# A change to a kernel

A Trainium2 kernel in raw Bass. Each change is traced through the code before it is run; then its result is given, and at the end why.

## The inputs

From the reference program:

~~~python
D_MODEL = 1024
BATCH = 1
SEQ = 512
DEPTH = 1
RET_HEADS = 4
RET_DK = 128
RET_DV = 256
RET_CHUNK = 128
ROPE_BASE = 10000.0
ATT_PATTERNS = ((128, 1), (512, 4), (2048, 16))
ATT_GROUPS = 3
ATT_HEADS_PER_GROUP = 4
ATT_HEADS = ATT_GROUPS * ATT_HEADS_PER_GROUP
ATT_DH = 128
ATT_QBLOCK = 128
REL_BUCKETS = 32
REL_MAX_EXACT = REL_BUCKETS // 2
REL_MAX_DIST = 2048
N_EXPERTS = 32
TOP_K = 4
D_EXPERT = D_MODEL
SWIGLU_LIMIT = 7.0
SWIGLU_ALPHA = 1.702
MOE_BLOCK = 128
EPS = 1e-6
GN_EPS = 1e-5
RET_QK_W = RET_HEADS * RET_DK
RET_V_W = RET_HEADS * RET_DV
ATT_W = ATT_HEADS * ATT_DH
ATT_OUT_W = ATT_HEADS_PER_GROUP * ATT_DH
IN_SPLITS = (RET_QK_W, RET_QK_W, RET_V_W, RET_V_W, ATT_W, ATT_W, ATT_W, D_MODEL, D_MODEL)
IN_W = 9728
MIX_WIDTH = D_MODEL
DA_HEADS = 4
DA_QK_DIM = 64
DA_V_DIM = 2 * DA_QK_DIM
DA_WIDTH = DA_HEADS * DA_V_DIM
GLA_HEADS = 4
GLA_V_DIM = 64
GLA_K_DIM = GLA_V_DIM // 2
GLA_WIDTH = GLA_HEADS * GLA_V_DIM
GLA_GATE_RANK = 16
GLA_GATE_NORM = 16.0
def setup_inputs(seed=0):
    out = dict(first_inputs(seed))
    for name, value in second_inputs(seed + 1).items():
        if name != "x":
            out[name + "_2"] = value
    for name, value in third_inputs(seed + 2).items():
        if name != "x":
            out[name + "_3"] = value
    return out
def setup_inputs(seed=0):
    import zlib
    import numpy as np
    out = dict(_drawn_inputs(seed))
    spreads = {}
    factors = {'b_mlp1': 5.074,
     'b_mlp2': 5.02,
     'rwkv_k_k_3': 6.966,
     'rwkv_ln_w_3': 8.0,
     'rwkv_ln_b_3': 8.0,
     'norm_final_3': 2.692}
    for name, (base, spread) in spreads.items():
        noise = np.random.default_rng([zlib.crc32(name.encode()), seed]).standard_normal(out[name].shape)
        drawn = base * np.exp(spread * noise) if base else spread * noise
        out[name] = jnp.asarray(drawn.astype(out[name].dtype))
    for name, factor in factors.items():
        out[name] = (out[name] * factor).astype(out[name].dtype)
    return out
~~~

## The kernel

This version passes the check below. Parts that the changes do not touch are left out, as marked.

~~~python
import math
from contextlib import ExitStack
from dataclasses import dataclass
from typing import Callable
import numpy as np
import concourse.bass as bass
from concourse import mybir
F32 = mybir.dt.float32
F32R = mybir.dt.float32r
I32 = mybir.dt.int32
ALU = mybir.AluOpType
ACT = mybir.ActivationFunctionType
AX = mybir.AxisListType.X
P = 128
D = 1024
S = 512
NT = S // P
# ... lines 18 to 23 left out
EXPERTS = 32
TOPK = 4
CAP = 128
# ... lines 27 to 54 left out
class Kit:
    def __init__(self, nc, ctx, A, out, stream):
# ... lines 57 to 59 left out
        self.hT = self.sb(ctx, "hT", [P, KD, S])
        self.ident = self.sb(ctx, "identity", [P, P])
        self.ones = self.sb(ctx, "ones", [P, P])
        self.ps = ctx.enter_context(nc.psum_tensor("psum", [P, 8, 512], F32))
        self.landed = [self.sem(f"slot{i}_landed") for i in range(RING)]
# ... lines 65 to 75 left out
        self.loads, self.loads_n = self.sem("loads"), 0
# ... lines 77 to 79 left out
    def sb(self, ctx, name, shape, dt=F32):
        return ctx.enter_context(self.nc.sbuf_tensor(name, shape, dt))
    def sem(self, name):
        sem = self.ctx.enter_context(self.nc.semaphore(name))
# ... lines 84 to 100 left out
    def load(self, eng, dst, src, **kw):
        eng.dma_start(dst, src, **kw).then_inc(self.loads, 16)
# ... lines 103 to 114 left out
    def slot(self, n, width=512):
# ... lines 116 to 136 left out
def linear(K, stage, kind, src, per_unit, act=None, dve=None, act_runs_ahead=2):
# ... lines 138 to 202 left out
class SplitAhead:
    def __init__(self, K, n):
        self.K, self.nc = K, K.nc
# ... lines 206 to 228 left out
    def make_low(self, po, n, place):
        raw, high, low = self.views(n, place)
        po.wait_ge(self.K.rounded, self.number(n, place))
        self.nc.gpsimd.tensor_tensor(low, raw, high.bitcast(F32), ALU.subtract).then_inc(self.K.split, 1)
# ... lines 233 to 238 left out
class SplitWeights(SplitAhead):
    def __init__(self, K, stage, last=None):
# ... lines 241 to 259 left out
    def used(self, ins, place):
# ... lines 261 to 288 left out
def linear_split(K, stage, kind, src, per_unit, act=None, dve=None, act_runs_ahead=2, paired=True, tiles=None,
                 after=None, guests=(), lead=None, parts=None, hold=False):
# ... lines 291 to 412 left out
        def scalar(sc, follow=None):
# ... lines 414 to 424 left out
        def vector(ve, follow=None):
# ... lines 426 to 468 left out
        self.K, self.vectors, self.at, r = K, vectors, {}, 0
# ... lines 470 to 481 left out
        K, r = self.K, self.n
# ... lines 483 to 487 left out
class Norm:
    def __init__(self, K, name, ctx, scale, shift, dst=None, pair=None, xn=None, junk=None):
        self.K, self.nc, self.scale, self.shift, self.dst, self.pair = K, K.nc, scale, shift, dst, pair
# ... lines 491 to 508 left out
    def dve_normed(self, ve):
# ... lines 510 to 513 left out
        nc.vector.tensor_scalar(ss[:, 0, :], ss[:, 0, :], 1.0 / D, EPS, ALU.mult, ALU.add).then_inc(self.var, 1)
# ... lines 515 to 528 left out
        bias = self.shift[:, k:k + 1] if self.shift is not None else 0.0
# ... lines 530 to 568 left out
class Modulation:
    def __init__(self, K, stage, ctx, c_cols, bias_cols, bias, gates, mods, gains, vector, sections, chunk, part_banks,
                 total_banks):
        self.K, self.nc, self.c, self.bias_cols, self.bias = K, K.nc, c_cols, bias_cols, bias
# ... lines 573 to 593 left out
    def act_begin(self, sc):
        self.nc.scalar.activation(self.cv, self.c, ACT.Sigmoid).then_inc(self.sig_done, 1)
    def dve_constants(self, ve):
        K, nc = self.K, self.nc
# ... lines 598 to 610 left out
        K, ahead = self.K, len(self.part_banks)
# ... lines 612 to 633 left out
    def dve_section(self, ve, i):
        K, nc, out, s = self.K, self.nc, self.total(i), self.sections[i]
# ... lines 636 to 642 left out
        nc.vector.tensor_tensor(self.diag[:, :, :], out.rearrange("p (k q) -> p k q", q=P),
                                K.ident[:, :].unsqueeze(1).to_broadcast([P, 4, P]), ALU.mult).then_inc(self.evac, 1)
# ... lines 645 to 648 left out
        bias = lambda sec: self.bias_cols[:, KD * (2 * i + sec % 3):KD * (2 * i + sec % 3) + KD]
# ... lines 650 to 658 left out
def enter(K, C, M, norm):
# ... lines 660 to 662 left out
    with nc.Block() as block:
        @block.sync
        def _(sp):
# ... lines 666 to 670 left out
            sp.nop().then_inc(norm.x_ready, 2 * NT)
# ... lines 672 to 689 left out
        def _(pe):
            pe.wait_ge(K.loads, K.loads_n)
# ... lines 692 to 713 left out
class Final:
    def __init__(self, K, name, ctx, gain):
        self.K, self.nc, self.gain = K, K.nc, gain
# ... lines 717 to 747 left out
    def dve_var(self, ve, t):
# ... lines 749 to 752 left out
        self.nc.vector.tensor_scalar(ss[:, t, 0:1], ss[:, t, 0:1], 1.0 / D, EPS, ALU.mult, ALU.add).then_inc(self.var, 1)
# ... lines 754 to 759 left out
def leave_and_enter(K, gain, C, key, C3, rows, dst, pair, xn, gb, bias, lam, M):
# ... lines 761 to 766 left out
    with ExitStack() as ctx:
# ... lines 768 to 770 left out
        with nc.Block() as block:
# ... lines 772 to 781 left out
            def _(sc):
# ... lines 783 to 797 left out
                for t in (1, 3):
                    nc.scalar.activation(K.x[:, t, :], N.xn[:, t, :], ACT.Copy, scale=r1[:, t:t + 1]).then_inc(residual, 1)
# ... lines 800 to 805 left out
            def _(ve):
# ... lines 807 to 814 left out
                nc.vector.tensor_scalar(s1[:, :], s1[:, :], 1.0 / D, EPS, ALU.mult, ALU.add).then_inc(var, 1)
# ... lines 816 to 821 left out
                nc.vector.tensor_scalar(s2[:, :], s2[:, :], 1.0 / D, EPS, ALU.mult, ALU.add).then_inc(var2, 1)
# ... lines 823 to 849 left out
def add_residual(K, stage, src, per_unit, gate=None, norm=None, final=None, guests=(), lead=None, parts=None):
    nc = K.nc
    tiles, after = K.sem(f"{stage}_tiles"), norm or final
# ... lines 853 to 904 left out
def retention(K, pair, retpair, spare, name, rel, hot, jobs):
# ... lines 906 to 912 left out
    with ExitStack() as ctx:
# ... lines 914 to 926 left out
        bias = BiasTables(K, name, ctx, rel, hot, jobs, AG * AH, 2,
                          [K.hT[:, a:a + 3, :].rearrange("p a n -> p (a n)") for a in (5, 2)])
        ps = K.ps
        with nc.Block() as block:
# ... lines 931 to 940 left out
            def _(pe):
# ... lines 942 to 955 left out
                for h in range(RH):
# ... lines 957 to 966 left out
                    else:
                        pe.wait_ge(K.loads, K.loads_n)
# ... lines 969 to 991 left out
            def _(sc):
# ... lines 993 to 997 left out
                for h in range(RH):
# ... lines 999 to 1018 left out
                    nc.scalar.activation(sg[:, :, :].rearrange("p t n -> p (t n)"),
                                         ps[:, 6:8, :].rearrange("p t n -> p (t n)"), ACT.Sigmoid).then_inc(g_done, 1)
# ... lines 1021 to 1028 left out
            def _(ve):
                def low_output(h):
                    ve.wait_ge(out_done, h + 1)
                    nc.vector.tensor_tensor(retpair[:, 1, 2 * h:2 * h + 2, :], ps[:, 2:4, :],
                                            retpair[:, 0, 2 * h:2 * h + 2, :].bitcast(F32), ALU.subtract).then_inc(low_done, 1)
                bias.dve_begin(ve)
                bias.dve_rows(ve)
                ve.wait_ge(K.loads, K.loads_n)
# ... lines 1037 to 1080 left out
class BiasTables:
    def __init__(self, K, name, ctx, rel, hot_dram, jobs, heads, bank, room):
        self.K, self.nc, self.rel, self.hot_dram, self.jobs, self.heads = K, K.nc, rel, hot_dram, jobs, heads
# ... lines 1084 to 1096 left out
    def sp_spread(self, sp):
# ... lines 1098 to 1105 left out
        for i, (_, _, w, step, base, table) in enumerate(self.jobs):
            src = self.scratch[i, base:base + P * (w - step)].rearrange("(p w) -> p w", w=w - step)
            sp.dma_start(table, src[:, 0:table.shape[1]]).then_inc(self.spread, 16)
# ... lines 1109 to 1124 left out
        self.K, self.nc, n_ = K, K.nc, lambda s: K.sem(f"b2_lam_{s}")
# ... lines 1126 to 1140 left out
        K, nc, gq, lv = self.K, self.nc, self.gq, self.lv
# ... lines 1142 to 1150 left out
        K, nc = self.K, self.nc
# ... lines 1152 to 1154 left out
def dilated(K, pair, attT, T0, T12, M):
# ... lines 1156 to 1161 left out
    scale = float(P) ** -0.5
    ps = K.ps
    with ExitStack() as ctx:
# ... lines 1165 to 1174 left out
        with nc.Block() as block:
# ... lines 1176 to 1253 left out
            def _(sc):
# ... lines 1255 to 1261 left out
                for h in range(AH):
# ... lines 1263 to 1283 left out
                    for c in range(4):
                        u = 4 * h + c
                        sc.wait_ge(maxed, u + 1)
                        nc.scalar.activation(s[:, u % 2, :], s[:, u % 2, :], ACT.Exp, bias=nm[:, u % 2:u % 2 + 1],
                                             scale=1.0, accum_out=l[:, u % 2:u % 2 + 1]).then_inc(softmax, 1)
# ... lines 1289 to 1340 left out
def route(K, wr, br, posm, gate, gsplit, units, tokens, h_rows):
# ... lines 1342 to 1344 left out
    exp_in, exp_out, loads0, counted = K.sem("rt_expin"), K.sem("rt_expout"), K.loads_n, K.sem("rt_counted")
# ... lines 1346 to 1348 left out
    unit_e, unit_f, unit_at, unit_last = units
    h_bank = lambda t: K.ps[:, 4 + 2 * (t % 2):6 + 2 * (t % 2), :]
    E = EXPERTS
    with ExitStack() as ctx:
# ... lines 1353 to 1373 left out
        with nc.Block() as block:
# ... lines 1375 to 1387 left out
            def _(pe):
                pe.wait_ge(K.loads, loads0 + 80)
# ... lines 1390 to 1416 left out
                nc.tensor.matmul(listing, K.ones[:, :], spread[:, :, :], start=True, stop=True).then_inc(listed, 1)
# ... lines 1418 to 1429 left out
            def _(ve):
                nc.vector.tensor_reduce(sums[:, :], K.ident[:, :].rearrange("p (g e) -> p e g", g=4), AX, ALU.add)\
                    .then_inc(sums_made, 1)
                ve.wait_ge(K.loads, loads0 + 80)
# ... lines 1434 to 1445 left out
                for t in range(NT):
                    K.dve_link(nc.vector.tensor_tensor_scan(cnt[:, :], K.ones[:, 0:E], same[:, t, :],
# ... lines 1448 to 1451 left out
                nc.vector.tensor_tensor(lg[:, :, :], lg[:, :, :], m8[:, :, 0:1].to_broadcast([P, NT, E]),
                                        ALU.subtract).then_inc(masked, 1)
# ... lines 1454 to 1461 left out
                K.dve_link(nc.vector.tensor_tensor(g, g, ssum[:, :].unsqueeze(2).to_broadcast([P, NT, E]), ALU.mult))
                K.dve_link(nc.vector.tensor_copy(gsplit[:, :, 0, :], g))
                nc.vector.tensor_tensor(gsplit[:, :, 1, :], g, gsplit[:, :, 0, :].bitcast(F32), ALU.subtract)
# ... lines 1465 to 1469 left out
                K.dve_link(nc.vector.tensor_scalar(posm[:, :, 0:E], posm[:, :, 0:E], 1.0, None, ALU.subtract))
                for far in range(spans):
                    h = held[:, :].rearrange("p (e b) -> p e b", b=spans)[:, :, far]
                    K.dve_link(nc.vector.tensor_scalar(h, K.ps[:, 2, 0:E], float(CAP * (far + 1)), None, ALU.is_gt))
                K.dve_link(nc.vector.tensor_tensor_scan(rank[:, :], K.ones[:, 0:E * spans], held[:, :], -1.0,
                                                        ALU.mult, ALU.add))
                K.dve_link(nc.vector.scalar_tensor_tensor(hit[:, :], rank[:, :], place[:, 0:1], held[:, :], ALU.is_equal,
                                                          ALU.mult))
                K.dve_link(nc.vector.tensor_tensor(lst[:, :, :], hit[:, :].unsqueeze(1).to_broadcast([P, 2, E * spans]),
                                                   code[:, :, :], ALU.mult))
                K.dve_link(nc.vector.tensor_reduce(found[:, :], lst[:, :, :], AX, ALU.add))
                nc.vector.tensor_tensor(spread[:, :, :], K.ident[:, 0:SPILLS].unsqueeze(1).to_broadcast([P, 2, SPILLS]),
                                        found[:, :].unsqueeze(2).to_broadcast([P, 2, SPILLS]), ALU.mult)\
                    .then_inc(found_done, 1)
                K.dve_link(nc.vector.memset(unit_f[:, EXPERTS:], 0.0))
                K.dve_link(nc.vector.memset(unit_at[:, :], 0.0))
                K.dve_link(nc.vector.tensor_copy(unit_f[:, 0:EXPERTS], number[:, :]))
                ve.wait_ge(listed, 1)
                K.dve_link(nc.vector.tensor_copy(unit_f[:, EXPERTS:EXPERTS + SPILLS], listing[:, 0, :]))
                K.dve_link(nc.vector.tensor_copy(unit_at[:, EXPERTS:EXPERTS + SPILLS], listing[:, 1, :]))
                K.dve_link(nc.vector.tensor_copy(unit_e[:, :], unit_f[:, :]))
                K.dve_link(nc.vector.tensor_scalar(unit_last[:, :], rank[:, E * spans - 1:], float(EXPERTS), None,
                                                   ALU.add))
# ... lines 1493 to 1498 stand in the diff
        n_ = lambda s: K.sem(f"moe_{s}")
        self.used, self.high, self.low = n_("used"), n_("high"), n_("low")
        self.picked, self.placed, self.read, self.staged = n_("picked"), n_("placed"), n_("read"), n_("staged")
        self.esel = n_("esel")
        self.gathered, self.scattered = K.moe_gathered, K.moe_scattered
        self.x_turned, self.xe_high, self.xe = n_("x_turned"), n_("xe_high"), n_("xe")
        self.clamped, self.sig, self.act_done = n_("clamped"), n_("sig"), n_("act_done")
# ... lines 1506 to 1515 left out
    def act_high(self, sc, u, j):
        chunk = j // 2
        sc.wait_ge(self.landed[self.ring_slot(chunk)], u * 32 + 16 * (chunk // RING + 1))
        sc.wait_ge(self.used, u * PER + (j - HALVES + 1))
# ... lines 1520 to 1523 left out
    def dve_low(self, ve, u, j):
        ve.wait_ge(self.high, u * PER + (j + 1))
        self.nc.vector.tensor_tensor(self.B["low"][:, j % HALVES, :], self.raw(j),
                                     self.B["high"][:, j % HALVES, :].bitcast(F32), ALU.subtract).then_inc(self.low, 1)
    def wait_low(self, eng, u, j):
        eng.wait_ge(self.low, u * PER + (j + 1))
    def split(self, part, eng, u, js, ahead):
        for j in js:
            if j < PER:
                part(eng, u, j)
            elif ahead:
                part(eng, u + 1, j - PER)
    def dve_pick(self, ve, v, first=False):
        nc, B = self.nc, self.B
        e = ve.value_load(B["unit_e"][0:1, bass.ds(v, 1)], min_val=0, max_val=EXPERTS - 1)
        if not first:
            ve.wait_ge(self.placed, v)
        at, pos = B["unit_at"][:, bass.ds(v, 1)], B["ps_posm"][:, :, bass.ds(e, 1)]
        nc.vector.tensor_copy(B["gcol"][:, :, 2:4], B["ps_gate"][:, :, :, bass.ds(e, 1)].rearrange("p t s a -> p t (s a)"))
        nc.vector.scalar_tensor_tensor(B["gcol"][:, :, 0:1], pos, at, B["from_end"].unsqueeze(2), ALU.subtract, ALU.subtract)
        nc.vector.scalar_tensor_tensor(B["pick"][:, :, :], pos.to_broadcast([P, NT, CAP]), at,
                                       B["iota"].unsqueeze(1).to_broadcast([P, NT, CAP]), ALU.subtract, ALU.is_equal)\
            .then_inc(self.picked, 1)
    def dve_stage(self, ve, v, first=False):
        nc, B = self.nc, self.B
        ve.wait_ge(self.placed, v + 1)
        if not first:
            ve.wait_ge(self.kept, v)
        nc.vector.tensor_scalar(B["source"][:, :], B["ps_place"][:, 0:1], -1.0, None, ALU.mult)
        nc.vector.tensor_reduce(B["gate_u"][:, bass.ds(v, 1)], B["ps_place"][:, 2:4], AX, ALU.add)\
# ... lines 1554 to 1561 stand in the diff
        flat = lambda part: B["xe"][:, part, :, :].rearrange("p k n -> p (k n)")
        self.nc.vector.tensor_tensor(flat(1), self.K.ps[:, 4:6, :].rearrange("p a n -> p (a n)"),
                                     flat(0).bitcast(F32), ALU.subtract).then_inc(self.xe, 1)
    def dve_y(self, ve, u, m):
        B = self.B
        if m == 0:
            ve.wait_ge(self.scattered, u * 16 + 16)
        ve.wait_ge(self.used, u * PER + (PER - 1 + m))
        self.nc.vector.scalar_tensor_tensor(B["ye"][:, m * 512:(m + 1) * 512], self.K.ps[:, 6 + m, :],
                                            B["gate_u"][:, bass.ds(u, 1)], B["gates_f"][:, m * 512:(m + 1) * 512],
                                            ALU.mult, ALU.mult).then_inc(self.y_ready, 1)
    def dve_unit(self, ve, u, ahead=True):
        nc, B = self.nc, self.B
        def low(*js):
            self.split(self.dve_low, ve, u, js, ahead)
        def low_of_turned(c):
            ve.wait_ge(self.aT_high, u * 4 + (c + 1))
            out = B["aT"][:, :, 2 * c:2 * c + 2, :]
            nc.vector.tensor_tensor(out[:, 1, :, :].rearrange("p a b -> p (a b)"), self.K.ps[:, 3, 0:256],
# ... lines 1581 to 1598 stand in the diff
        multiply(0)
        if ahead:
            self.dve_stage(ve, u + 1)
        low(10)
# ... lines 1603 to 1632 left out
    def pool_gather(self, po, v, first=False):
# ... lines 1634 to 1637 left out
        self.nc.gpsimd.indirect_dma_start(self.B["xg"][:, :], None, self.B["h_rows"],
                                          bass.IndirectOffsetOnAxis(ap=self.B["source"][:, 0:1], axis=0))\
            .then_inc(self.gathered, 16)
    def pool_keep(self, po, u):
# ... lines 1642 to 1644 left out
        self.nc.gpsimd.tensor_copy(self.B["rows"][:, :], self.B["source"][:, :]).then_inc(self.kept, 1)
# ... lines 1646 to 1650 left out
    def pool_scatter(self, po, u):
# ... lines 1652 to 1654 left out
        self.nc.gpsimd.indirect_dma_start(self.B["y_rows"],
                                          bass.IndirectOffsetOnAxis(ap=self.B["target"][:, 0:1], axis=0),
# ... lines 1657 to 1665 left out
        self.nc.scalar.activation(self.B["xe"][:, 0, :, :].rearrange("p k n -> p (k n)"),
                                  self.K.ps[:, 4:6, :].rearrange("p a n -> p (a n)"), ACT.Copy).then_inc(self.xe_high, 1)
    def act_unit(self, sc, u, ahead=True):
        nc, B = self.nc, self.B
# ... lines 1670 to 1678 stand in the diff
            nc.scalar.activation(B["aT"][:, 0, 2 * c:2 * c + 2, :].rearrange("p a b -> p (a b)"),
                                 self.K.ps[:, 3, 0:256], ACT.Copy).then_inc(self.aT_high, 1)
        high(6, 7, 8, 9)
# ... lines 1682 to 1696 left out
    def pe_place(self, pe, v, first=False):
        nc, B = self.nc, self.B
        out = B["ps_place"]
# ... lines 1700 to 1702 left out
        nc.tensor.matmul(out, B["eye"][:, :], B["slot_base"][:, :], start=True, stop=False)
        for t in range(NT):
            ins = nc.tensor.matmul(out, B["pick"][:, t, :], B["gcol"][:, t, :], start=False, stop=(t == NT - 1))
# ... lines 1706 to 1712 left out
    def pe_unit(self, pe, u, ahead=True):
        nc, ps, B = self.nc, self.K.ps, self.B
        def turn(c):
            pe.wait_ge(self.act_done, u * 4 + (c + 5))
# ... lines 1717 to 1721 left out
        def product(out, lhs, j, k0, started):
            pe.wait_ge(self.high, u * PER + (j + 1))
# ... lines 1724 to 1729 left out
            for k in range(2):
                ins = nc.tensor.matmul(out, lhs[:, 0, k0 + k, :], low[:, k, :], start=False, stop=(k0 + k == KD - 1))
            ins.then_inc(self.used, 1)
# ... lines 1733 to 1739 stand in the diff
            if c:
                turn(c - 1)
            if c == 0 and ahead:
# ... lines 1743 to 1754 left out
def expert_source(A, e, chunk):
    return A["w_experts"][bass.ds(e, 1), chunk].rearrange("e p n -> p (e n)")
def mixture(K, posm, gate, gsplit, units, rows, gates_f):
    nc, A, ring = K.nc, K.A, K.stream
    first, last = ring.span["moe"]
    unit_e, unit_f, unit_at, unit_last = units
    h_rows, y_rows = rows
    assert last - first == RING and 12 % RING == 0 and PER % HALVES == 0 and PER % 6 == 0
    loads0, after = K.loads_n, SplitAhead(K, last)
    with ExitStack() as ctx:
# ... lines 1765 to 1785 stand in the diff
        y_complete = K.sem("moe_y_complete")
        pair = lambda t: K.ps[:, 6 * ((t + 1) % 2):6 * ((t + 1) % 2) + 2, :]
        with nc.Block() as block:
            @block.sync
            def _(sp):
# ... lines 1791 to 1797 stand in the diff
                    X.wait_low(sp, u, 2 * chunk + 1)
                    sp.dma_start(K.ring[:, X.ring_slot(chunk), :], expert_source(A, e, (chunk + RING) % 12))\
                        .then_inc(X.landed[X.ring_slot(chunk)], 16)
                n1 = sp.value_load(unit_last[0:1, 0:1], min_val=EXPERTS - 1, max_val=EXPERTS + SPILLS - 1)
# ... lines 1802 to 1805 left out
                with sp.Fori(0, n1) as u:
                    e = sp.value_load(unit_e[0:1, bass.ds(u, 1)], min_val=0, max_val=EXPERTS - 1)
                    for chunk in range(RING):
                        refill(u, e, chunk)
                    e = sp.value_load(unit_e[0:1, bass.ds(u + 1, 1)], min_val=0, max_val=EXPERTS - 1)
                    for chunk in range(RING, 12):
                        refill(u, e, chunk)
                e = sp.value_load(unit_e[0:1, bass.ds(n1, 1)], min_val=0, max_val=EXPERTS - 1)
# ... lines 1814 to 1817 left out
                    K.issue(sp, n)
                sp.wait_ge(X.scattered, n1 * 16 + 32)
                sp.sem_inc(y_complete, 1)
                sp.wait_ge(y_complete, 1)
# ... lines 1822 to 1837 stand in the diff
                X.dve_esel(ve, 0)
                X.dve_pick(ve, 0, True)
                nc.vector.tensor_tensor(b2[:, :], b2[:, :], gates_f[0:EXPERTS, :], ALU.mult).then_inc(b2_ready, 1)
# ... lines 1841 to 1849 stand in the diff
                    ve.wait_ge(bias_done, t + 1)
                    x = K.x[:, t, :]
                    nc.vector.tensor_tensor(x, pair(t).rearrange("p a n -> p (a n)"), x, ALU.add).then_inc(y_started, 1)
                X.dve_xe_low(ve, 0)
# ... lines 1854 to 1858 left out
            def _(po):
                n1 = po.value_load(unit_last[0:1, 0:1], min_val=EXPERTS - 1, max_val=EXPERTS + SPILLS - 1)
                X.pool_gather(po, 0, True)
                po.nop().then_inc(X.aimed, 1)
                po.wait_ge(X.y_stored, 16 * (NT + 1))
                nc.gpsimd.indirect_dma_start(y_rows, bass.IndirectOffsetOnAxis(ap=B["target"][:, 0:1], axis=0),
# ... lines 1865 to 1870 left out
            def _(sc):
                n1 = sc.value_load(unit_last[0:1, 0:1], min_val=EXPERTS - 1, max_val=EXPERTS + SPILLS - 1)
                for j in range(HALVES):
                    X.act_first_high(sc, j)
# ... lines 1875 to 1882 stand in the diff
                X.act_unit(sc, n1, ahead=False)
                after.high_ahead(sc)
            @block.tensor
            def _(pe):
                n1 = pe.value_load(unit_last[0:1, 0:1], min_val=EXPERTS - 1, max_val=EXPERTS + SPILLS - 1)
                pe.nop().then_inc(X.a_turned, 4)
                pe.nop().then_inc(K.chunk_used, RING)
                for t in range(NT):
                    ins = nc.tensor.transpose(K.ps[0:EXPERTS, 3, t * P:(t + 1) * P], gate[:, t, 0:EXPERTS],
# ... lines 1892 to 1897 left out
                for t in range(NT):
                    if t >= 2:
                        pe.wait_ge(y_started, t - 1)
                    for m in range(2):
                        ins = nc.tensor.matmul(pair(t)[:, m, :], gT[:, t * P:(t + 1) * P], b2[:, m * 512:(m + 1) * 512],
# ... lines 1903 to 1909 stand in the diff
                X.pe_unit(pe, n1, ahead=False)
def block1(K):
    nc, A = K.nc, K.A
    with ExitStack() as ctx:
        gates = K.sb(ctx, "b1_gates", [P, 2, D])
# ... lines 1915 to 1921 left out
        with nc.sbuf_tensor("b1_merged", [P, KD, S], F32) as merged:
            with nc.sbuf_tensor("b1_pair", [P, 2, KD, S], F32R) as pair, ExitStack() as mid:
                with ExitStack() as entry:
# ... lines 1925 to 1927 left out
                    enter(K, C, M, Norm(K, "b1_norm", entry, mods[:, 0, :], mods[:, 1, :], K.hT, pair))
# ... lines 1929 to 1953 left out
            with ExitStack() as leave:
                add_residual(K, "w_o", merged, 2, gate=gates[:, 0, :],
                             norm=Norm(K, "b1_norm2", leave, mods[:, 2, :], mods[:, 3, :], K.hT))
# ... lines 1957 to 1998 left out
DH, DQK, DV = 4, 64, 128
# ... lines 2000 to 2025 left out
def group_norm(K, name, view, groups, width, eps, centre=False):
# ... lines 2027 to 2050 left out
def turn_tiles(K, name, sources, dests, scale=None):
# ... lines 2052 to 2069 left out
def diff_attention(K, name, qT, kT, v, TB, neg_lam, a_out, ss, M, G):
    nc, ps = K.nc, K.ps
# ... lines 2072 to 2076 left out
    with ExitStack() as ctx:
# ... lines 2078 to 2085 left out
        with nc.Block() as block:
# ... lines 2087 to 2130 left out
            def _(sc):
                def soften(u):
                    b, n = u % 2, (u % NT + 1) * P
                    sc.wait_ge(maxed, u + 1)
                    for m in range(2):
                        nc.scalar.activation(s[:, b, m, 0:n], s[:, b, m, 0:n], ACT.Exp, bias=nm[:, b, m:m + 1],
                                             scale=1.0, accum_out=l[:, b, m:m + 1]).then_inc(softmax, 1)
# ... lines 2138 to 2190 left out
        self.K = K
        sb = lambda name, shape: ctx.enter_context(K.nc.sbuf_tensor(f"tail_{name}", shape, F32, side="right"))
# ... lines 2193 to 2198 left out
        K, A = self.K, self.K.A
# ... lines 2200 to 2208 left out
def rest_projections(K, pair, rest, glrT, qk, qkT, gq):
    nc, ps = K.nc, K.ps
# ... lines 2211 to 2215 left out
    with ExitStack() as ctx:
# ... lines 2217 to 2221 left out
        with nc.Block() as block:
# ... lines 2223 to 2253 left out
            def _(sc):
# ... lines 2255 to 2269 left out
                for i in range(2 * DH):
                    sc.wait_ge(turned, i + 1)
                    nc.scalar.activation(qkT[:, i // DH, i % DH, :], ps[:, turn_bank[i], :], ACT.Identity,
                                         scale=gq if i < DH else 1.0, bias=0.0).then_inc(copied, 1)
# ... lines 2274 to 2291 left out
def mixture_tail(K, G, glrT, qk, rest, ss, pool_scale, mixedT):
    nc, ps = K.nc, K.ps
    zdone, absd, ln_in, lndone, la_ready, cum, sub, expd, decd, qk_ready, turned, qkT_ready, scored, masked = (
        K.sem(f"gla_{n}") for n in "z abs ln_in ln la cum sub exp dec qk turned qkT scored masked".split())
# ... lines 2296 to 2304 left out
    with ExitStack() as ctx:
# ... lines 2306 to 2319 left out
        with nc.Block() as block:
            @block.tensor
            def _(pe):
                pe.wait_ge(K.loads, K.loads_n)
# ... lines 2324 to 2405 left out
            def _(sc):
                nc.scalar.activation(flat(gate), flat(gr), ACT.Sigmoid).then_inc(gated, 1)
# ... lines 2408 to 2410 left out
                nc.scalar.activation(flat(az), flat(az), ACT.Exp, scale=-1.0).then_inc(ln_in, 1)
# ... lines 2412 to 2417 left out
                nc.scalar.activation(flat(en), ps[:, 1, :], ACT.Exp, scale=-1.0).then_inc(expd, 1)
# ... lines 2419 to 2436 left out
            def _(ve):
                nc.vector.tensor_scalar(ms[:, :], ss[:, :, :].rearrange("p t h -> p (t h)"), 1.0 / DV, EPS, ALU.mult,
                                        ALU.add).then_inc(a_var, 1)
                ve.wait_ge(K.loads, K.loads_n)
# ... lines 2441 to 2460 left out
                nc.vector.tensor_tensor(flat(el), ps[:, 2, :], flat(z), ALU.subtract).then_inc(sub, 1)
# ... lines 2462 to 2521 left out
def block2(K):
    nc, A = K.nc, K.A
    with ExitStack() as ctx:
        K.later = Later(K, K.later_ctx)
# ... lines 2526 to 2530 left out
        with ExitStack() as mix:
# ... lines 2532 to 2544 left out
            with nc.sbuf_tensor("b2_pair", [P, 2, KD, S], F32R) as pair:
# ... lines 2546 to 2562 left out
        pair = K.pair = K.pair_ctx.enter_context(nc.sbuf_tensor("pair", [P, 2, KD, S], F32R, side="right"))
# ... lines 2564 to 2566 left out
        with nc.sbuf_tensor("b2_ffT", [P, FFN_T, S], F32) as ffT, ExitStack() as leave:
            up = swiglu_up(K, "b2_up", leave, pair, ffT)
# ... lines 2569 to 2573 left out
HD = 64
# ... lines 2575 to 2577 left out
RW_T = 4
RW_H = 8
CT = P // RWKV_C
# ... lines 2581 to 2596 left out
class Prepare:
    def __init__(self, K, ctx, keep, feat, col):
        self.K, self.nc, self.feat, self.col = K, K.nc, feat, col
# ... lines 2600 to 2602 left out
        self.summed, self.clamped, self.root, self.inverse, self.spread, self.unit = (
            n_(s) for s in ("summed", "clamped", "root", "inverse", "spread", "unit"))
# ... lines 2605 to 2643 left out
    def pe_w(self, pe, w2):
        pe.wait_ge(self.tanhd, 1)
        for c in range(RW_T):
            if c == 3:
                pe.wait_ge(self.clamped, 1)
# ... lines 2649 to 2675 left out
    def act_root(self, sc):
        sc.wait_ge(self.clamped, 1)
        self.nc.scalar.activation(self.rn, self.rn, ACT.Sqrt).then_inc(self.root, 1)
    def act_sigmoids(self, sc):
        nc = self.nc
        nc.scalar.activation(self.sgT[:, :], self.feat[:, 13, :], ACT.Sigmoid)
        for c in range(RW_T):
            sc.wait_ge(self.w_done, c + 1)
            nc.scalar.activation(self.ld[:, c, :], self.bank(c), ACT.Sigmoid, bias=self.one("w0", c)).then_inc(self.w_sig, 1)
        for c in range(RW_T):
            sc.wait_ge(self.a_done, c + 1)
            nc.scalar.activation(self.a[:, c, :], self.bank(c), ACT.Sigmoid, bias=self.one("a0", c)).then_inc(self.a_sig, 1)
# ... lines 2688 to 2690 left out
    def act_exps(self, sc, c):
        sc.wait_ge(self.scanned, c + 1)
        self.nc.scalar.activation(self.ld[:, c, :], self.a[:, c, :], ACT.Exp, scale=DECAY_SCALE).then_inc(self.grown, 1)
        sc.wait_ge(self.grown, c + 1)
        self.nc.scalar.activation(self.a[:, c, :], self.a[:, c, :], ACT.Exp, scale=-DECAY_SCALE).then_inc(self.shrunk, 1)
    def dve_begin(self, ve):
        K, nc = self.K, self.nc
        nc.vector.memset(self.hsel[:, 2:32], 0.0).then_inc(self.padded, 1)
        nc.vector.tensor_scalar(self.omk[:, :], self.col("k_a", RW_T), -1.0, 1.0, ALU.mult, ALU.add)
    def dve_clamp(self, ve):
        ve.wait_ge(self.summed, 1)
        self.nc.vector.tensor_scalar(self.rn, self.K.ps[:, 4, :], 1e-24, None, ALU.max).then_inc(self.clamped, 1)
# ... lines 2703 to 2741 left out
def forget_sums(K, fcols, neg_f, R):
    nc, ps, A = K.nc, K.ps, K.A
    absd, expd, lnd, spread, summed, loaded = (K.sem(f"ff_{n}") for n in "abs exp ln spread sum loaded".split())
    with ExitStack() as ctx:
# ... lines 2746 to 2750 left out
        with nc.Block() as block:
# ... lines 2752 to 2758 left out
            def _(ve):
# ... lines 2760 to 2769 left out
                nc.vector.tensor_copy(lfb[:, :, :, :].rearrange("p t h n -> p (t h) n"),
                                      fcols[:, :, :].rearrange("p t h -> p (t h)").unsqueeze(2)
                                      .to_broadcast([P, NT * 4, P])).then_inc(spread, 1)
# ... lines 2773 to 2777 left out
            def _(sc):
                R.act_begin(sc)
                sc.wait_ge(absd, 1)
                nc.scalar.activation(az[:, :, :], az[:, :, :], ACT.Exp, scale=-1.0).then_inc(expd, 1)
# ... lines 2782 to 2800 left out
def causal_attention(K, qkT, v, neg_f, y, R):
    nc, ps, A = K.nc, K.ps, K.A
# ... lines 2803 to 2805 left out
    with ExitStack() as ctx:
# ... lines 2807 to 2812 left out
        with nc.Block() as block:
# ... lines 2814 to 2856 left out
            def _(sc):
                def soften(u):
                    n, b = (u % NT + 1) * P, u % 2
                    sc.wait_ge(maxed, u + 1)
                    for m in range(2):
                        nc.scalar.activation(s[:, b, m, 0:n], s[:, b, m, 0:n], ACT.Exp, bias=nm[:, b, m:m + 1],
                                             scale=1.0, accum_out=l[:, u % 4, m:m + 1]).then_inc(softmax, 1)
# ... lines 2864 to 2879 left out
            def _(ve):
                def soften(u):
# ... lines 2882 to 2895 left out
                    nc.vector.tensor_tensor(s[:, b, :, i * P:n], s[:, b, :, i * P:n],
                                            mask[:, :].unsqueeze(1).to_broadcast([P, 2, P]), ALU.add).then_inc(diag, 1)
# ... lines 2898 to 2900 left out
                ve.wait_ge(K.loads, K.loads_n)
# ... lines 2902 to 2941 left out
def rwkv_scan(K, feat, beta, decay_end, vtok, y):
    nc, ps, A = K.nc, K.ps, K.A
# ... lines 2944 to 2948 left out
    loads0 = K.loads_n
# ... lines 2950 to 2956 left out
    with ExitStack() as ctx:
# ... lines 2958 to 2961 left out
        R = K.sb(ctx, "rs_R", [P, NT, H, P])
        tok = K.sb(ctx, "rs_tokb", [P, NT, 2, 512])
        st = K.sb(ctx, "rs_st", [P, 2, RW_T, HD])
        abT, T, TT, X = (K.hT[:, 2 * i:2 * i + 2, :].rearrange("p a (b n) -> p (a b) n", n=C) for i in range(4))
# ... lines 2966 to 2970 left out
        eye = id2[:, :].unsqueeze(1).unsqueeze(1).to_broadcast([P, CT, RW_T, HD])
# ... lines 2972 to 2977 left out
        with nc.Block() as block:
# ... lines 2979 to 3153 left out
            def _(ve):
                ve.wait_ge(K.loads, loads0 + 32)
# ... lines 3156 to 3169 left out
                nc.vector.tensor_tensor(TT, ident, TT, ALU.subtract).then_inc(t_new, 1)
# ... lines 3171 to 3192 left out
                for t in range(NT):
                    ve.wait_ge(corr_done, NT)
                    r = rho[:, :, t * P:(t + 1) * P].rearrange("p c (a n) -> p c a n", n=C)
                    nc.vector.tensor_tensor(r, r, ps[:, 0:4, t * P:(t + 1) * P].rearrange("p a (c n) -> p c a n", n=C),
                                            ALU.subtract).then_inc(rt_ready, 1)
                for t in range(NT):
                    ve.wait_ge(g_done, 2 * (t // 2) + 2)
                    nc.vector.tensor_tensor(G[:, t * CT:(t + 1) * CT, :, :], eye,
                                            ps[:, 4:8, (t % 2) * 256:(t % 2) * 256 + 256]
                                            .rearrange("p a (c d) -> p a c d", d=HD), ALU.subtract).then_inc(g_ready, 1)
# ... lines 3203 to 3212 left out
def rwkv_finish(K, y, ya, R, col, out):
    nc, ps, A = K.nc, K.ps, K.A
# ... lines 3215 to 3221 left out
    with ExitStack() as ctx:
# ... lines 3223 to 3228 left out
        with nc.Block() as block:
# ... lines 3230 to 3280 left out
            def _(ve):
                def centre(h):
                    K.dve_link(nc.vector.tensor_reduce(mean[:, h, :], part(y, h), AX, ALU.add))
                    K.dve_link(nc.vector.tensor_scalar(mean[:, h, :], mean[:, h, :], 1.0 / HD, None, ALU.mult))
                    nc.vector.tensor_tensor(part(y, h), part(y, h), spread(mean, h), ALU.subtract).then_inc(centred, 1)
# ... lines 3286 to 3310 left out
def conv_up(K, stage, ctx, pair, cw, ffT):
# ... lines 3312 to 3314 left out
    copied, conv, sig, made = (K.sem(f"cu_{n}") for n in "copied conv sig made".split())
# ... lines 3316 to 3329 left out
    def scalar(sc, follow):
        for j in range(units + 1):
# ... lines 3332 to 3334 left out
            for i in range(4):
# ... lines 3336 to 3344 left out
                if j and i == 3:
# ... lines 3346 to 3348 left out
                    nc.scalar.activation(sg, c[:, 0:2, :], ACT.Sigmoid).then_inc(sig, 1)
    def vector(ve, follow):
        K.dve_link(nc.vector.memset(u[:, :, :, 0:2], 0.0))
        for j in range(units):
# ... lines 3353 to 3370 left out
            ve.wait_ge(sig, j + 1)
# ... lines 3372 to 3376 left out
def block3(K):
    nc, A = K.nc, K.A
    with ExitStack() as ctx:
# ... lines 3380 to 3403 left out
        with ExitStack() as ffn:
# ... lines 3405 to 3407 left out
            with ExitStack() as leave:
                add_residual(K, "b3_out", K.hT, 2, gate=gates[:, 0, :],
                             norm=Norm(K, "b3_norm2", leave, mods[:, 2, :], mods[:, 3, :], K.hT, pair), guests=taps)
            ffT = K.sb(ffn, "b3_ffT", [P, FFN_T, S])
            n = 2 * FFN_T
            up = conv_up(K, "b3_up", ffn, pair, lambda j: taps[j // 2].cols[:, (j % 2) * n:(j % 2 + 1) * n], ffT)
            add_residual(K, "b3_down", ffT, 6, gate=gates[:, 1, :],
                         final=Final(K, "b3_final", ffn, A["norm_final_3"]), lead=up, parts=parts_in(pair))
def t5_bucket(dist, max_dist):
    exact = 16
    d = np.maximum(dist, 1).astype(np.float32)
    large = exact + (np.log(d / np.float32(exact)) / np.float32(math.log(max_dist / exact)) * np.float32(16))\
        .astype(np.int32)
    return np.where(dist < exact, dist, np.minimum(large, 31))
# ... lines 3422 to 3427 left out
def shape_constants():
    c = {"k_ident": np.eye(P, dtype=np.float32)}
# ... lines 3430 to 3440 left out
    dist = np.stack([128 * t + f - p for t in range(NT)], 1)
    c["k_decay"] = np.stack([np.where(dist >= 0, np.exp(np.maximum(dist, 0) * g), 0.0) * RDK ** -0.5 for g in log_g],
# ... lines 3443 to 3449 left out
    c["k_before"] = (p < f).astype(np.float32)
    spans = S // CAP - 1
    ids = np.stack([np.repeat(np.arange(EXPERTS), spans), np.tile(CAP * (1 + np.arange(spans)), EXPERTS)])
    c["k_spans"] = np.broadcast_to(ids.astype(np.float32), (P, 2, EXPERTS * spans)).copy()
# ... lines 3454 to 3460 stand in the diff
    same = p // GC == f // GC
    c["k_gla_tri"] = np.stack([same & (p <= f), same], 1).astype(np.float32)
    c["k_gla_heads"] = (p // GDK == np.arange(GH * GDV)[None, :] // GDV).astype(np.float32)
    bands = []
    for win in WINDOWS:
        inside = (f - p >= 0) & (f - p < win)
        eye = (p == f).astype(np.float32)
        head = inside / np.minimum(f + 1, win).astype(np.float32) - eye
        before = ((f + P - p) < win) / np.float32(win)
        bands.append(np.stack([head, inside / np.float32(win) - eye, before], 1))
    c["k_pool"] = np.stack(bands, 1).astype(np.float32)
    c["k_upto"] = (p <= f).astype(np.float32)
    c["k_future"] = np.where(f > p, np.float32(NEG), np.float32(0.0)).astype(np.float32)
# ... lines 3474 to 3480 left out
    wide = np.stack([joins(1), chunk & (p < f), chunk & (p <= f)] + [joins(n).T for n in LEVELS] +
# ... lines 3482 to 3484 left out
def expert_layout(w1, b1, w2):
    w1 = w1[0].reshape(EXPERTS, 2, 4, P, 4, 256, 2).transpose(0, 4, 1, 3, 2, 6, 5).reshape(EXPERTS, 8, P, SLOT)
    w2 = w2[0].reshape(EXPERTS, 4, 2, P, 2, 512).transpose(0, 1, 3, 4, 2, 5).reshape(EXPERTS, 4, P, SLOT)
    b1 = b1[0].reshape(EXPERTS, 4, 256, 2).transpose(0, 1, 3, 2).reshape(EXPERTS, 2 * D)
    return {"w_experts": np.concatenate([w1, w2], 1), "b_experts": b1}
# ... lines 3490 to 3496 left out
        K = Kit(nc, ctx, A, out, stream)
# ... lines 3498 to 3501 left out
_OUT = (1, S, D)
# ... lines 3503 to 3527 left out
~~~

## The check

Each version is built for the chip and then run in the instruction-level simulator with its race detector on. The run must end, and the outputs must be finite and agree with the reference within bounds. A version can fail by a data race, a semaphore race, a deadlock, NaN or inf, wrong values, a read of memory that it has not written, or a refusal by the build. The simulator fills memory that was never written with NaN and refuses most reads of bytes that still belong to an earlier tile.

## Change 1, to the kernel above

~~~diff
--- before.py
+++ after.py
@@ -1493,6 +1493,8 @@
 HALVES = 6
 PER = 2 * 12
 ROWS = S + P
+LIMIT, ALPHA = 7.0, 1.702
+SIG_LIMIT = 1.0 / (1.0 + math.exp(-ALPHA * LIMIT))
 class Experts:
     def __init__(self, K, bufs):
         self.K, self.nc, self.B = K, K.nc, bufs
@@ -1554,8 +1556,8 @@
             .then_inc(self.staged, 1)
     def dve_esel(self, ve, v):
         B = self.B
-        self.nc.vector.tensor_scalar(B["esel"][:, :], B["ps_row"].to_broadcast([64, CAP]),
-                                     B["unit_f"][0:64, bass.ds(v, 1)], None, ALU.is_equal).then_inc(self.esel, 1)
+        self.nc.vector.tensor_scalar(B["esel"][:, :], B["ps_row"].to_broadcast([P, CAP]),
+                                     B["unit_f"][:, bass.ds(v, 1)], None, ALU.is_equal).then_inc(self.esel, 1)
     def dve_xe_low(self, ve, v):
         B = self.B
         ve.wait_ge(self.xe_high, v + 1)
@@ -1581,18 +1583,17 @@
                                     out[:, 0, :, :].rearrange("p a b -> p (a b)").bitcast(F32), ALU.subtract)\
                 .then_inc(self.aT, 1)
         def clamp(c):
-            up = self.K.ps[:, c % 2, :]
             ve.wait_ge(self.used, u * PER + (4 * c + 4))
-            nc.vector.tensor_scalar(B["glu"][:, c % 2, :], up[:, 0:256], 7.0, None, ALU.min).then_inc(self.clamped, 1)
-            nc.vector.tensor_scalar(up[:, 256:512], up[:, 256:512], 7.0, -7.0, ALU.min, ALU.max).then_inc(self.clamped, 1)
-            ve.wait_ge(self.clamped, u * 12 + (3 * c + 8))
-            nc.vector.scalar_tensor_tensor(B["lin"][:, c % 2, :], up[:, 256:512], 1.0, B["glu"][:, c % 2, :],
-                                           ALU.add, ALU.mult).then_inc(self.clamped, 1)
+            nc.vector.tensor_scalar(B["lin"][:, c % 2, :], self.K.ps[:, c % 2, 256:512], 1.0 + LIMIT, 1.0 - LIMIT,
+                                    ALU.min, ALU.max).then_inc(self.clamped, 1)
         def multiply(c):
             ve.wait_ge(self.sig, u * 4 + (c + 1))
-            ve.wait_ge(self.clamped, u * 12 + (3 * c + 9))
-            nc.vector.tensor_tensor(B["a"][:, c % 2, :], B["lin"][:, c % 2, :], B["sig"][:, c % 2, :], ALU.mult)\
-                .then_inc(self.act_done, 1)
+            ve.wait_ge(self.clamped, u * 8 + (2 * c + 1))
+            nc.vector.scalar_tensor_tensor(B["glu"][:, c % 2, :], B["sig"][:, c % 2, :], SIG_LIMIT, B["lin"][:, c % 2, :],
+                                           ALU.min, ALU.mult).then_inc(self.clamped, 1)
+            ve.wait_ge(self.clamped, u * 8 + (2 * c + 2))
+            nc.vector.scalar_tensor_tensor(B["a"][:, c % 2, :], self.K.ps[:, c % 2, 0:256], LIMIT, B["glu"][:, c % 2, :],
+                                           ALU.min, ALU.mult).then_inc(self.act_done, 1)
         low(6, 7, 8)
         clamp(0)
         low(9)
@@ -1670,9 +1671,9 @@
         def high(*js):
             self.split(self.act_high, sc, u, js, ahead)
         def sigmoid(c):
-            sc.wait_ge(self.clamped, u * 12 + (3 * c + 7))
+            sc.wait_ge(self.used, u * PER + (4 * c + 4))
             sc.wait_ge(self.act_done, u * 4 + (c + 3))
-            nc.scalar.activation(B["sig"][:, c % 2, :], B["glu"][:, c % 2, :], ACT.Sigmoid, scale=1.702)\
+            nc.scalar.activation(B["sig"][:, c % 2, :], self.K.ps[:, c % 2, 0:256], ACT.Sigmoid, scale=ALPHA)\
                 .then_inc(self.sig, 1)
         def turned(c):
             sc.wait_ge(self.a_turned, u * 4 + (c + 5))
@@ -1733,7 +1734,7 @@
         pe.wait_ge(self.xe, u + 1)
         pe.wait_ge(self.esel, u + 1)
         for c in range(4):
-            pe.wait_ge(self.clamped, u * 12 + (3 * c + 3))
+            pe.wait_ge(self.act_done, u * 4 + (c + 3))
             nc.tensor.matmul(ps[:, c % 2, :], B["esel"][:, :], B["b1"][:, c * 512:(c + 1) * 512], start=True, stop=False)
             for i in range(4):
                 product(ps[:, c % 2, :], B["xe"], 4 * c + i, 2 * i, True)
@@ -1765,21 +1766,22 @@
         sb = lambda name, shape, dt=F32: K.sb(ctx, f"moe_{name}", shape, dt)
         lane = lambda i: K.hT[:, i, :].rearrange("p (b n) -> p b n", b=2)
         iota, from_end, slots = sb("iota", [P, CAP]), sb("from_end", [P, NT]), sb("slots", [P, 8])
-        b1raw, b2, gT = K.hT[0:64, 0:4, :].rearrange("p a n -> p (a n)"), sb("b2", [EXPERTS, D]), sb("gT", [EXPERTS, S])
+        b1raw, b2, gT = K.hT[:, 0:4, :].rearrange("p (a l) n -> p a (l n)", l=1), sb("b2", [EXPERTS, D]), sb("gT", [EXPERTS, S])
         table = K.ps[:, 2, :]
         B = {"ps_posm": table[:, 0:NT * EXPERTS].rearrange("p (t e) -> p t e", e=EXPERTS),
              "ps_gate": table[:, 128:384].rearrange("p (t s e) -> p t s e", s=2, e=EXPERTS),
-             "ps_row": K.ps[0:64, 2, 384:385], "ps_place": table[:, 388:392], "from_end": from_end[:, :],
+             "ps_row": table[:, 384:385], "ps_place": table[:, 388:392], "from_end": from_end[:, :],
              "unit_e": unit_e, "unit_f": unit_f, "unit_at": unit_at, "gates_f": gates_f,
              "h_rows": h_rows, "y_rows": y_rows, "iota": iota[:, :],
              "sig": lane(4), "glu": lane(5), "lin": lane(6), "a": lane(7),
-             "b1": sb("b1", [64, 2 * D], F32R), "eye": sb("eye", [P, P], F32R), "slot_base": sb("slot_base", [P, 4], F32R),
+             "b1": sb("b1", [P, 2 * D], F32R), "eye": sb("eye", [P, P], F32R), "slot_base": sb("slot_base", [P, 4], F32R),
              "gate_u": sb("gate_u", [P, EXPERTS + SPILLS + 1]), "gcol": sb("gcol", [P, NT, 4], F32R),
-             "pick": sb("pick", [P, NT, CAP], F32R), "esel": sb("esel", [64, CAP], F32R), "source": sb("source", [P, 1], I32),
+             "pick": sb("pick", [P, NT, CAP], F32R), "esel": sb("esel", [P, CAP], F32R), "source": sb("source", [P, 1], I32),
              "rows": sb("rows", [P, 1], I32), "target": sb("target", [P, 1], I32), "xg": sb("xg", [P, D]), "xe": sb("xe", [P, 2, KD, CAP], F32R),
              "aT": sb("aT", [P, 2, KD, CAP], F32R), "ye": sb("ye", [P, D]),
              "high": sb("high", [P, HALVES, HALF], F32R), "low": sb("low", [P, HALVES, HALF], F32R)}
         X = Experts(K, B)
+        b1_part = lambda i: B["b1"][:, :].rearrange("p (a n) -> p a n", n=512)[:, :, 256 * i:256 * i + 256]
         made, b1_high, b1_ready = K.sem("moe_made"), K.sem("moe_b1_high"), K.sem("moe_b1_ready")
         gate_turned, gate_copied, b2_ready = K.sem("moe_gate_turned"), K.sem("moe_gate_copied"), K.sem("moe_b2_ready")
         bias_done, y_started = K.sem("moe_bias_done"), K.sem("moe_y_started")
@@ -1791,7 +1793,7 @@
                 K.load(sp, iota[:, :], A["k_iota"])
                 K.load(sp, from_end[:, :], A["k_from_end"])
                 K.load(sp, slots[:, :], A["k_slots"])
-                for i in range(2):
+                for i in range(4):
                     K.load(sp, K.hT[32 * i:32 * i + 32, 0:4, :].rearrange("p a n -> p (a n)"), A["b_experts"])
                 K.load(sp, b2[:, :], A["b_mlp2"][0])
                 def refill(u, e, chunk):
@@ -1822,16 +1824,15 @@
             @block.vector
             def _(ve):
                 n1 = ve.value_load(unit_last[0:1, 0:1], min_val=EXPERTS - 1, max_val=EXPERTS + SPILLS - 1)
-                ve.wait_ge(K.loads, loads0 + 96)
+                ve.wait_ge(K.loads, loads0 + 128)
                 nc.vector.tensor_copy(B["gcol"][:, :, 0:2], slots[:, 1:3].unsqueeze(1).to_broadcast([P, NT, 2]))
                 nc.vector.tensor_copy(B["ps_posm"], posm[:, :, 0:EXPERTS])
                 nc.vector.tensor_copy(B["ps_gate"], gsplit[:, :, :, :].bitcast(F32))
-                nc.vector.tensor_copy(B["ps_row"], slots[0:64, 5:6])
+                nc.vector.tensor_copy(B["ps_row"], slots[:, 5:6])
                 nc.vector.tensor_copy(B["slot_base"][:, :], slots[:, 0:4])
                 nc.vector.tensor_scalar(B["target"][:, :], slots[:, 0:1], -1.0, None, ALU.mult)
                 nc.vector.tensor_copy(B["eye"][:, :], K.ident[:, :]).then_inc(made, 1)
                 ve.wait_ge(made, 1)
-                ve.nop().then_inc(X.clamped, 6)
                 ve.nop().then_inc(X.act_done, 4)
                 ve.nop().then_inc(X.aT, 4)
                 ve.nop().then_inc(X.y_ready, 2)
@@ -1841,9 +1842,11 @@
                 ve.wait_ge(gate_turned, 1)
                 nc.vector.tensor_copy(gT[:, :], K.ps[0:EXPERTS, 3, :]).then_inc(gate_copied, 1)
                 X.dve_stage(ve, 0, True)
-                ve.wait_ge(b1_high, 1)
-                nc.vector.tensor_tensor(B["b1"][32:64, :], b1raw[32:64, :], B["b1"][32:64, :].bitcast(F32), ALU.subtract)\
+                ve.wait_ge(b1_high, 2)
+                nc.vector.tensor_tensor(b1_part(0)[32:64], b1raw[32:64, :, 0:256], b1_part(0)[32:64].bitcast(F32), ALU.subtract)\
                     .then_inc(b1_ready, 1)
+                nc.vector.scalar_tensor_tensor(b1_part(1)[32:64], b1raw[32:64, :, 256:512], 1.0,
+                                               b1_part(1)[32:64].bitcast(F32), ALU.add, ALU.subtract).then_inc(b1_ready, 1)
                 for j in range(HALVES):
                     X.dve_low(ve, 0, j)
                 for t in range(NT):
@@ -1875,8 +1878,10 @@
                 for chunk in range(RING):
                     K.wait_chunk(sc, first + chunk)
                     sc.nop().then_inc(X.landed[X.ring_slot(chunk)], 16)
-                sc.wait_ge(K.loads, loads0 + 96)
-                nc.scalar.activation(B["b1"][:, :], b1raw, ACT.Copy).then_inc(b1_high, 1)
+                sc.wait_ge(K.loads, loads0 + 128)
+                nc.scalar.activation(b1_part(0), b1raw[:, :, 0:256], ACT.Copy).then_inc(b1_high, 1)
+                nc.scalar.activation(b1_part(1), b1raw[:, :, 256:512], ACT.Identity, scale=1.0, bias=K.ones[:, 0:1])\
+                    .then_inc(b1_high, 1)
                 X.act_xe(sc, 0)
                 with sc.Fori(0, n1) as u:
                     X.act_unit(sc, u)
@@ -1903,7 +1908,7 @@
                                                start=True, stop=True)
                     ins.then_inc(bias_done, 1)
                 X.pe_x_turn(pe, 0)
-                pe.wait_ge(b1_ready, 1)
+                pe.wait_ge(b1_ready, 2)
                 pe.wait_ge(y_started, NT)
                 with pe.Fori(0, n1) as u:
                     X.pe_unit(pe, u)
@@ -3454,7 +3459,7 @@
     c["k_iota"] = np.broadcast_to(np.arange(CAP, dtype=np.float32), (P, CAP)).copy()
     tok, slot = np.arange(S).reshape(NT, P).T, np.arange(P)
     c["k_from_end"] = (tok - S).astype(np.float32)
-    c["k_slots"] = np.stack([-S - slot, 0 * slot, 0 * slot, 0 * slot, 0 * slot, slot % EXPERTS, 0 * slot, 0 * slot], 1)\
+    c["k_slots"] = np.stack([-S - slot, 0 * slot, 0 * slot, 0 * slot, 0 * slot, np.where(slot < 2 * EXPERTS, slot % EXPERTS, -1), 0 * slot, 0 * slot], 1)\
         .astype(np.float32)
     q = np.arange(640)
     c["k_hot2"] = hot_rows(511 - q, 511 - q >= 0, 128)
~~~

### Trace

1. The hunks, in order.
- Constants: `LIMIT`, `ALPHA`, `SIG_LIMIT` are added.
- `dve_esel`: `esel`, `ps_row` and `unit_f` go from 64 to 128 partitions.
- `clamp`: one instruction; reads `ps[:, c % 2, 256:512]`, writes `lin`, `clamped` +1.
- `multiply`: two instructions; writes `glu`, then `a`; the second reads `ps[:, c % 2, 0:256]`.
- `sigmoid`: waits on `used` instead of `clamped`; reads PSUM bank `c % 2` instead of `glu`.
- `pe_unit`: the bias matmul waits on `act_done` instead of `clamped`.
- Buffers: `b1raw` becomes [128, 4, 512]; `b1`, `esel`, `ps_row` span 128 partitions; `b1_part` is added.
- Sync: four loads of `b_experts` instead of two.
- Vector prologue: `loads0 + 128`, a wider `ps_row` copy, the preset of `clamped` by 6 is removed.
- Vector: two low-part instructions on `b1`, `b1_high` 2, `b1_ready` +2.
- Scalar: `loads0 + 128`, two activations into `b1`.
- Tensor: `b1_ready` 2.
- `k_slots` column 5 is -1 for slots 64 and above.

2. Do the loads still add up? The printed loads are iota, from_end, slots, four of `b_experts` and `b2`: 8 × 16 = 128. The old version had 6 × 16 = 96, which matches its constant. Both waits ask for the full 128, so only all eight completions meet them. The four loads fill `K.hT` partitions 0 to 127, rows 0:4, which is all of `b1raw`. The body of `K.load` that keeps `loads_n` is left out.

3. Is the bias arithmetic kept? `expert_layout` orders `b1` as (chunk, part, 256), so columns 0:256 of each 512 are the glu bias and 256:512 the linear bias. ScalarE writes `b1_part(0)` as the rounded raw value and `b1_part(1)` as the rounded raw + 1, on all 128 partitions, `b1_high` reaching 2. VectorE then replaces partitions 32:64 with raw − high and (raw + 1) − high. All operands of those two start at partition 32, and they touch disjoint columns. `ps_row` holds 0..31, 0..31, then -1; `unit_f` holds expert numbers or 0, so `esel` rows 64 to 127 are 0 against finite `b1` rows. The matmul gives high + low, with the 1 folded in. Clipping to [-6, 8] equals clip(z, -7, 7) + 1, and min(sigmoid(αx), SIG_LIMIT) equals sigmoid(α·min(x, 7)) by monotony. The values agree with the old form. `unit_f` is written with `[:, ...]` slices in `route`; its allocation is left out.

4. Does `clamped` count right without its preset? Each c now gives two increments, 8 a unit. If the vector order were clamp(0), multiply(0), clamp(1), ..., then for u = 0: clamp(0) → 1, multiply(0) waits 1, `glu` → 2, waits 2; c = 3 waits 7 and 8; u = 1, c = 0 waits 9 and 10. The printed order is `clamp(0)`, `low(9)`, `multiply(0)`, which fits. The places of clamp(1) to multiply(3) are left out. The removed `ve.nop().then_inc(X.clamped, 6)` served three old waits, in `clamp`/`multiply`, `sigmoid` and `pe_unit`, and all are rewritten in the diff.

5. Is the bank free when TensorE reuses it? `act_done` is preset to 4, so multiply number n = 4u + c brings it to n + 5. The new wait `u * 4 + (c + 3)` = n + 3 is met by multiply n − 2, the last user of bank `c % 2`. For u = 0, c = 0 and 1 need 3 and 4, given by the preset; c = 2 needs 5, multiply(0); u = 1, c = 0 needs 7, multiply(2) of unit 0. That last instruction of multiply follows `sig` and both `clamped` waits, so the sigmoid and the clamp of that bank are complete too. No cycle forms: the `used` that multiply n − 2 needs comes from products issued before this wait. The reuse is ordered.

6. Are `sig`, `lin` and `glu` guarded in SBUF? `sigmoid` keeps `act_done` ≥ n + 3, so multiply n − 2 has read `sig[:, c % 2]`. The read of `lin` follows `clamped` 2c + 1 and the read of `glu` follows 2c + 2. Each `scalar_tensor_tensor` takes at most one tensor from PSUM. These read-after-write pairs close on explicit waits.

7. Who touches bank `c % 2` once the products finish? The new clamp reads:

`ve.wait_ge(self.used, u * PER + (4 * c + 4))`, then `tensor_scalar(B["lin"][...], self.K.ps[:, c % 2, 256:512], ...)`.

The new sigmoid reads:

`sc.wait_ge(self.used, u * PER + (4 * c + 4))`, `sc.wait_ge(self.act_done, u * 4 + (c + 3))`, then `activation(B["sig"][...], self.K.ps[:, c % 2, 0:256], ...)`.

`K.ps` is [128, 8, 512] fp32, so index `c % 2` is one 2 KiB bank, and both reads cover all 128 partitions, hence all four quadrants.

8. Is either read ordered after the other? For u = 0, c = 0, both engines are released by `used` reaching 4. The second wait of `sigmoid` asks `act_done` ≥ 3, already met by the preset. For c = 2 it asks 5, which is multiply(0); clamp(2) is not covered by that. For any n, the wait n + 3 orders the sigmoid after multiply n − 2 only. In the other direction, `clamp` waits only on `used`; the wait on `sig` stands in `multiply`, after the clamp. Both function bodies are printed whole in the diff. The one printed call before `clamp(0)` is `low(6, 7, 8)`, which waits on `high` for halves 6 to 8; ScalarE issues `high(6, 7, 8, 9)` at the head of `act_unit`, and those increments say nothing of a sigmoid that needs `used` 4. In the old code the sigmoid read `glu` in SBUF behind `clamped`, and only VectorE read the bank. That wait on `clamped` is the one the diff removes.

9. Do two reads at disjoint columns count as a conflict? The Trainium skill, "PSUM — Partial Sum Buffer", states that two different engines on one bank and quadrant at the same time raise the collision error, a ScalarE read against a VectorE read included, whether or not the columns differ, and that colliding readers mostly get wrong data. Its rule is to guard by bank and quadrant with a semaphore, not by address. This kernel is raw Bass, so only the written semaphores order the pair, and step 8 finds none. The ScalarE read of bank 0 columns 0:256 and the VectorE read of bank 0 columns 256:512 are an unordered pair, first at u = 0, c = 0.

10. The remaining PSUM reader, the second instruction of `multiply`, reads columns 0:256 after `ve.wait_ge(self.sig, ...)`, so it is ordered behind the sigmoid. Space: `b1` stays 8 KiB a partition and `esel` 512 bytes; only the partition counts grow. The `b1raw` rearrange with `l=1` keeps [128, 4, 512], and the bias operand `K.ones[:, 0:1]` is a [128, 1] SBUF pointer.

11. Weighing. The load counts, the bias split, the arithmetic and the bank reuse by TensorE close on printed lines. The one open finding is the bank conflict of steps 7 to 9: the missing order is a property of the code on every schedule, and it recurs for each c of each unit. No earlier fault was found in the prologue. The forecast is a data race, reported as a PSUM bank conflict between `sigmoid(0)` on ScalarE and `clamp(0)` on VectorE on bank 0 in the first expert unit. A pass would need the detector to let two readers of disjoint columns in one bank through.

Verdict before the run: it fails with a data race (chance of passing: 27 in 100).

### Result

The version failed with a data race.

~~~text
PsumBankConflict: PSUM bank conflict (core 0): Activation READ(psum) and the earlier DVE READ(psum) both use PSUM bank 0, partitions 0-31, and nothing orders them: the earlier instruction is DVE instruction #382 and engine Activation is only synchronized with DVE instructions through #375.
Prior Instruction I-6086 : DVE TensorScalarPtr wait:S[moe_used]>=R[DVE_tmp_6083] out=[dt.float32@hT_set+3072:[[4096, 128], [1, 256]]] in=[dt.float32@psum_set+256:[[4096, 128], [1, 256]], 8, -6] op0=AluOpType.min reverse0=False op1=AluOpType.max reverse1=False apply_transpose=False is_tensor_scalar_addr=False is_scalar_tensor_tensor=False is_tensor_tensor_scan=False negate_second_output=False  update:S[moe_clamped]++1
Current Instruction I-6612 : ACT Activation wait:S[moe_act_done]>=R[Activation_tmp_6609] out=[dt.float32@hT_set+2048:[[4096, 128], [1, 256]]] in=[dt.float32@psum_set:[[4096, 128], [1, 256]], 0, 1.702, 0] func=ActivationFunctionType.Sigmoid  update:S[moe_sig]++1
~~~

## Trying a fix

Step 8 found it: I-6086 (DVE #382, bounds 8 and -6) is `clamp`, I-6612 (scale 1.702) `sigmoid`, both on bank 0. DVE is known only through #375. A repair can order `sigmoid` behind `clamp`; its replaced `clamped` wait did so, now with count 2c + 1.

~~~diff
--- before.py
+++ after.py
@@ -1672,5 +1672,5 @@
             self.split(self.act_high, sc, u, js, ahead)
         def sigmoid(c):
-            sc.wait_ge(self.used, u * PER + (4 * c + 4))
+            sc.wait_ge(self.clamped, u * 8 + (2 * c + 1))
             sc.wait_ge(self.act_done, u * 4 + (c + 3))
             nc.scalar.activation(B["sig"][:, c % 2, :], self.K.ps[:, c % 2, 0:256], ACT.Sigmoid, scale=ALPHA)\
~~~

`clamp` waits on `used`, so `clamped` carries the order behind both the products and the VectorE read. The next increment, from `multiply(c)`, waits on this sigmoid's `sig`, so the new wait is not raced. The old sigmoid also waited for the clamp of its c, so no new cycle is expected. The count assumes clamp and multiply alternate, likely in the left-out calls; a different order or a hidden second fault remains the risk. Chance of passing: 86 in 100.

The patched version passed the check.

The pass confirms that the `clamped` wait closes the conflict; it was not run on a chip. The patch cures the fault and gives up the overlap of the two reads. Two clauses of the try, on the replaced wait and on the old sigmoid, are loose: the old `3 * c + 7` covered only the first of the three `clamped` increments per c, not all of `clamp`. The left-out order of calls, assumed in the forecast, was accepted.

## Why change 1 failed

The rule comes from the message and from the Trainium skill, "PSUM — Partial Sum Buffer": two engines may not use one bank and quadrant unordered, even two readers of different columns. Before the change the sigmoid read `B["glu"]` in SBUF behind a `clamped` wait, so only VectorE read the bank. On a chip the skill page reports a collision error and mostly wrong read data when such reads overlap.

The trace in hindsight. Steps 7 to 9 decided it. One count in step 4 is off: the diff removes four old waits on `clamped`, not three, one each in `clamp`, `multiply`, `sigmoid` and `pe_unit`; its conclusion stands. The result settles the doubt of step 11: the detector refuses two readers of disjoint columns. The message names bank 0 but no unit; the first unit, chunk 0, is likely. Step 4 rested on the left-out order of the later `clamp` and `multiply` calls, step 2 on the left-out rest of `K.load`, step 3 on the left-out allocation of `unit_f`, and step 8 on the left-out placement of `sigmoid`. The patched version leaves those lines as they were, and the check accepts them.

To carry over. In raw Bass, when a change adds or moves an access to PSUM, list every engine that touches that bank and quadrant and find a wait, a chain of waits or a draining barrier that orders each pair of accesses from different engines, readers included. Waiting on the same producer count does not by itself order two engines with each other.
